# A change to a kernel

A Trainium2 kernel in raw Bass. Each change is traced through the code before it is run; then its result is given, and at the end why.

## The inputs

From the reference program:

~~~python
D_MODEL = 1024
BATCH = 1
SEQ = 256
DEPTH = 1
D_MIX = D_MODEL
D_LRU = D_MIX // 2
D_ATTN = D_MIX - D_LRU
N_LRU_BLOCKS = 8
LRU_BLOCK = D_LRU // N_LRU_BLOCKS
CONV_WIDTH = 4
LRU_C = 8.0
N_HEADS = 8
HEAD_DIM = D_ATTN // N_HEADS
MOBA_BLOCK = 256
MOBA_TOPK = 3
Q_CHUNK = 32
REL_BUCKETS = 32
REL_MAX_DIST = 128
N_GROUPS = 4
EXPERTS_PER_GROUP = 8
N_EXPERTS = N_GROUPS * EXPERTS_PER_GROUP
EXPERT_TOPK = 2
D_EXPERT = 256
MOE_ROWS = 128
LN_EPS = 1e-5
DEEPNORM_ALPHA = (2.0 * DEPTH) ** 0.25
DEEPNORM_BETA = (8.0 * DEPTH) ** -0.25
N_MOD = 6
D_IN_PROJ = 2 * D_LRU + 3 * D_ATTN
DEPTH_2 = 4
N_MIXERS = 3
N_SUB = 3
NORM_EPS = 1e-6
D_FF = 2816
MACARON_W = 0.5
N_A = (DEPTH_2 + 2) // 3
N_B = (DEPTH_2 + 1) // 3
N_C = DEPTH_2 // 3
N_A_VRES = max(N_A - 1, 0)
RW_HEAD = 64
RW_HEADS = D_MODEL // RW_HEAD
RW_DECAY_LORA = max(32, int(round(1.8 * D_MODEL ** 0.5 / 32)) * 32)
RW_AAA_LORA = max(32, int(round(1.8 * D_MODEL ** 0.5 / 32)) * 32)
RW_GN_EPS = 64e-5
MB_GROUPS = 8
def setup_inputs(seed=0):
    out = dict(first_inputs(seed))
    for name, value in second_inputs(seed + 1).items():
        if name != "x":
            out[name + "_2"] = value
    return out
def setup_inputs(seed=0):
    import zlib
    import numpy as np
    out = dict(_drawn_inputs(seed))
    spreads = {}
    factors = {'b_ada': 3.141,
     'conv_b': 7.651,
     'w_gate_a': 2.778,
     'b_gate_a': 8.0,
     'b_gate_x': 8.0,
     'norm_lru_g': 8.0,
     'norm_attn_g': 8.0,
     'b_router_group': 8.0,
     'b_router_expert': 26.595,
     'rw_w1_2': 8.0,
     'rw_w2_2': 8.0,
     'rw_a0_2': 6.151,
     'rw_k_k_2': 3.685,
     'rw_k_a_2': 3.339,
     'rw_ln_w_2': 5.434,
     'rw_ln_b_2': 8.0,
     'rw_v0_2': 64.0,
     'rw_v1_2': 21.52,
     'mb_conv_b_2': 7.457,
     'mb_D_2': 3.614,
     'mb_norm_g_2': 4.056,
     'sw_q_norm_2': 8.0,
     'sw_k_norm_2': 8.0,
     'sw_sinks_2': 64.0,
     'rw_v2_2': 8.0}
    for name, (base, spread) in spreads.items():
        noise = np.random.default_rng([zlib.crc32(name.encode()), seed]).standard_normal(out[name].shape)
        drawn = base * np.exp(spread * noise) if base else spread * noise
        out[name] = jnp.asarray(drawn.astype(out[name].dtype))
    for name, factor in factors.items():
        out[name] = (out[name] * factor).astype(out[name].dtype)
    return out
~~~

## The kernel

This version passes the check below. Parts that the changes do not touch are left out, as marked.

~~~python
from contextlib import ExitStack
import numpy as np
import concourse.bass as bass
from concourse import mybir
P = 128
SEQ = 256
D = 1024
KC = D // P
D_LRU, D_ATTN = 512, 512
HEADS_A, HEAD = 8, 64
REL_BUCKETS, REL_MAX_DIST = 32, 128
N_GROUPS, PER_GROUP = 4, 8
N_EXPERTS = N_GROUPS * PER_GROUP
D_EXPERT = 256
WINDOWS = N_GROUPS + 1
DEPTH_2, N_SUB = 4, 3
D_FF = 2816
GLU = 256
LN_EPS, NORM_EPS, GN_EPS = 1e-5, 1e-6, 64e-5
ALPHA = 2.0 ** 0.25
# ... lines 21 to 26 stand in the diff
LEVELS = 6
HALF = P // 2
F32 = mybir.dt.float32
ALU = mybir.AluOpType
ACT = mybir.ActivationFunctionType
AX = mybir.AxisListType.X
# ... lines 33 to 40 left out
def rows_padded(w):
    out = np.zeros((P, w.shape[1]), w.dtype)
    out[:w.shape[0]] = w
    return out
def glu_unit(wa, wb, wo):
    down = wo.reshape(2, P, D).transpose(1, 0, 2).reshape(P, 2 * D)
    return np.concatenate(columns_of_blocks(wa) + columns_of_blocks(wb) + [down], axis=1)
def expert_unit(w1, w3, w2):
# ... lines 49 to 54 stand in the diff
        for j in range(0, cols, P):
            plan.append(((name, j // P), k // P * min(P, cols - j)))
    blocks("w_in", D, 2 * D_LRU + 2 * D_ATTN)
    plan += [(("w_v", j), 2 * D) for j in range(2)]
    plan += [(("gate_a", 0), D_LRU), (("gate_x", 0), D_LRU)]
    blocks("w_out", D, D)
# ... lines 61 to 64 left out
    for i in range(DEPTH_2):
        for j in range(D_FF // GLU):
            plan.append(((f"ffn{i}0", j), UNIT))
        if i % 3 == 0:
# ... lines 69 to 76 left out
            blocks(f"a1{n}", D, 64)
            plan.append(((f"w2{n}", 0), D))
            plan.append(((f"a2{n}", 0), D))
            blocks(f"g1{n}", D, 160)
            plan.append(((f"g2{n}", 0), D))
            plan.append(((f"g2{n}", 1), D))
# ... lines 83 to 89 stand in the diff
            plan.append((("sw_v", 0), 2 * D))
            blocks("sw_o", D, D)
        plan.append(("unit", 0))
        for j in range(D_FF // GLU):
            plan.append(((f"ffn{i}1", j), UNIT))
    return plan
def place_weights(plan=None):
    place, fill, last = {}, [], {}
    full = True
    for key, n in plan or weight_plan():
# ... lines 100 to 111 left out
    rows, at = [], 0
    for u in range(len(fill)):
        rows.append(None if u in repeated else at)
        at += u not in repeated
    return rows, at
def weight_arrays(inp):
    out = {}
    def blocks(name, w):
        for j, a in enumerate(columns_of_blocks(w)):
            out[(name, j)] = a
# ... lines 122 to 126 left out
    for key in ("gate_a", "gate_x"):
# ... lines 128 to 143 left out
    for n in range(2):
# ... lines 145 to 147 left out
        for name, up, down in (("w", "rw_w1_2", "rw_w2_2"), ("a", "rw_a1_2", "rw_a2_2"), ("g", "rw_g1_2", "rw_g2_2")):
            blocks(f"{name}1{n}", inp[up][n])
            for j in range(0, inp[down].shape[1], P):
                w = inp[down][n, j:j + P]
                if name == "a":
                    w = np.concatenate([np.zeros_like(w), w])
# ... lines 154 to 160 stand in the diff
    k = qkv[:, q_end:k_end]
    crossed = k.reshape(D, 2, 2, HEAD)[:, :, ::-1].reshape(D, SW_KV * HEAD)
    blocks("sw_qk", np.concatenate([qkv[:, :q_end], k, crossed], axis=1))
    out[("sw_v", 0)] = columns_of_blocks(qkv[:, k_end:], 2 * P)[0]
    blocks("sw_o", inp["sw_w_o_2"][0])
    return out
# ... lines 167 to 179 left out
    place, at = {}, 0
# ... lines 181 to 188 left out
        at, n = place[name]
# ... lines 190 to 214 left out
    at, n = place["router_b"]
# ... lines 216 to 222 left out
    place, at = {}, 0
# ... lines 224 to 227 left out
def const_array():
# ... lines 229 to 231 left out
        at, n = place[name]
# ... lines 233 to 237 left out
    row, col = i[:, None] % HALF, np.arange(HALF)[None, :]
# ... lines 239 to 268 left out
        self.sem = nc.semaphore(name).__enter__()
        self.before = 0
        self.made = 0
    def count(self, n):
        self.made += n
        return n
    def at(self, k):
        return self.before + k
class Core:
    def __init__(self, nc, stream, cols_dram, consts_dram, place, fill):
        self.nc, self.stream, self.place, self.fill = nc, stream, place, fill
        self.cols_dram, self.consts_dram = cols_dram, consts_dram
        self.rows, _ = stream_rows(place, fill)
# ... lines 282 to 284 left out
        at = nc.sbuf_base
# ... lines 286 to 288 left out
        at = nc.sbuf_base
        self.bufs = sb("bufs", [P, 10, 2048])
# ... lines 291 to 295 left out
        at = nc.sbuf_base
# ... lines 297 to 300 left out
        self.mod = sb("mod", [P, 9 * KC])
# ... lines 302 to 305 left out
        self.by_token = sb("by_token", [P, 8])
        self.zeros = nc.alloc_sbuf_tensor("zeros_split", [P, 4 * P], mybir.dt.float32r)
        self.rstd = sb("rstd", [P, SEQ])
        self.small = sb("small", [P, 704])
        self.state = sb("state", [P, 2, 512])
        self.narrow = self.state[:, 0, :].rearrange("p (b t) -> p b t", b=2)
        self.psum = nc.alloc_psum_tensor("banks", [P, 8, 512], F32)
# ... lines 313 to 323 left out
    def const(self, name):
        at, n = const_plan()[0][name]
        return self.consts[:, at:at + n]
    def load_const(self, sync, name, dst):
        at, n = const_plan()[0][name]
        s = self.event("constant_loaded")
        sync.dma_start(dst, self.consts_dram[:, at:at + n]).then_inc(s.sem, s.count(16))
        sync.wait_ge(s.sem, s.made)
    def col(self, name):
        at, n = column_plan()[0][name]
        return self.cols[:, at:at + n]
    def event(self, name):
        if name not in self.names:
            self.names[name] = Event(self.nc, name)
        return self.names[name]
# ... lines 339 to 342 left out
    def load_ahead(self, sync, upto_key, upto=0, after=None):
        if upto_key:
            upto = min(len(self.fill), self.place[upto_key][0] + SLOTS)
        for u in range(self.loaded_units, upto):
            if u >= SLOTS:
                sync.wait_ge(self.freed.sem, u - SLOTS + 1)
            n = self.fill[u]
            if self.rows[u] is None:
                expert = u - self.place[("moe", N_EXPERTS)][0]
                source = self.stream[bass.ds(self.group_base + expert, 1), :, 0:n].rearrange("a p n -> p (a n)")
            else:
                source = self.stream[self.rows[u], :, 0:n]
            sync.dma_start(self.ring[:, u % SLOTS, 0:n], source)\
                .then_inc(self.loaded[u % SLOTS].sem, self.loaded[u % SLOTS].count(16))
            if after:
                after(u - SLOTS)
        self.loaded_units = max(self.loaded_units, upto)
    def weights(self, pe, key):
        unit, at, n, _ = self.place[key]
        pe.wait_ge(self.loaded[unit % SLOTS].sem, 16 * (unit // SLOTS + 1))
        return self.ring[:, unit % SLOTS, at:at + n]
    def used(self, pe, key, instruction, done=None):
        last_of_unit = self.place[key][3]
        if done:
            instruction.then_inc(done.sem, done.count(1))
            if last_of_unit:
                pe.wait_ge(done.sem, done.made)
                pe.nop().then_inc(self.freed.sem, self.freed.count(1))
        elif last_of_unit:
            instruction.then_inc(self.freed.sem, self.freed.count(1))
    def project(self, pe, key, rhs, out, done=None, kcs=KC, m=P, arrived=None):
# ... lines 374 to 383 left out
    unit, at, n, _ = core.place[key]
# ... lines 385 to 388 left out
def weight_low(core, dve, b, key, slots):
    if b < core.split_early:
        return
    high, low = core.event("w_high"), core.event("w_low")
    unit, at, n, _ = core.place[key]
    dve.wait_ge(high.sem, high.at(b + 1 - core.split_early))
    dve.tensor_tensor(core.ring_split[unit % SLOTS][:, at:at + n], core.ring[:, unit % SLOTS, at:at + n],
                      slots[b % len(slots)].bitcast(F32), ALU.subtract).then_inc(low.sem, low.count(1))
def weight_parts(core, b, key, slots, kcs=KC):
    unit, at, n, _ = core.place[key]
# ... lines 399 to 404 left out
def project_split(core, pe, b, key, slots, x, out, done, kcs=KC):
    low = core.event("w_low")
    w = weight_parts(core, b, key, slots, kcs)
    if b >= core.split_early:
        pe.wait_ge(low.sem, low.at(b + 1 - core.split_early))
    for k in range(kcs):
        last = three_products(pe, out, [part[:, k, :] for part in w], [part[:, k, :] for part in x], k == 0, k == kcs - 1)
    core.used(pe, key, last, done)
def project_first_pair(core, pe, keys, slots, x, bank, arrived, done, kcs=KC, per=1):
    low = core.event("w_low")
# ... lines 415 to 430 left out
def chain(core, eng, name):
    s = core.event(f"{name}_step")
    def link(instruction):
        instruction.then_inc(s.sem, s.count(1))
        eng.wait_ge(s.sem, s.made)
        return instruction
    return link
# ... lines 438 to 456 left out
        self.core, self.c_row = core, core.bufs[:, 3, D:2 * D]
        self.slots = [*b(7), core.bufs[:, 1, D:2 * D], core.bufs[:, 5, D:2 * D], core.state[:].rearrange("p a n -> p (a n)"),
                      *b(4), *b(5), *b(6), *b(7), *b(4), *b(5), *b(8), core.bufs[:, 3, 0:D], *b(9), *b(6)]
# ... lines 460 to 469 left out
        at = 4 * LATER_HALVES[i // 4] + i % 4
# ... lines 471 to 477 left out
        core, part = self.core, slice(at, at + KC)
        return dve.tensor_tensor(core.mod[:, part], core.mod_sums[:, part], core.col("b_ada")[:, part], ALU.add)
def first_ada_stage(core, x_in, cent, squares):
    slots = [core.bufs[:, 4 + 2 * q:6 + 2 * q, :].rearrange("p b n -> p (b n)") for q in range(3)] + [core.ring[:, 2, 0:4 * D]]
    c_row = core.bufs[:, 3, D:2 * D]
    table = core.small[:, 0:HEADS_A]
    rows = [core.bufs[:, 1 + q, :] for q in range(2)]
    buckets = core.bufs[:, 0, 0:2 * SEQ]
    bank = lambda h: core.psum[:, 4 + h % 4, :]
    with core.nc.Block() as block:
# ... lines 488 to 492 left out
        table_ready, buckets_loaded, distances, copied, stored = (
# ... lines 494 to 569 left out
def pair_sums(core, pool, squares, squared, paired, per=1, offset=0, pairs=KC // 2):
# ... lines 571 to 574 left out
def token_sums(core, pe, rows, bank, arrived, summed, n=KC, per=1, first=0):
# ... lines 576 to 582 left out
def paired_sums(core, pe, squares, bank, paired, squared, summed):
    ones = core.const("ones")[:, 0:1]
# ... lines 585 to 596 left out
        last = pe.matmul(core.psum[:, bank, 0:SEQ], core.const("ones"), rows[:, c, :], start=(c == 0), stop=(c == KC - 1))
    last.then_inc(summed.sem, summed.count(1))
def spread_tokens(core, pe, column, bank, spread, at=0):
    for t in range(2):
        last = pe.matmul(core.psum[:, bank, at + t * P:at + (t + 1) * P],
                         core.by_token[:, column + t:column + t + 1].to_broadcast([P, P]), core.const("ident"),
                         start=True, stop=True)
# ... lines 604 to 606 left out
        at = t * heads + 2 * c
        last = pe.matmul(core.psum[:, bank, at:at + 2], rows[:, c, t * P:(t + 1) * P], core.const("heads")[:, 0:P:HEAD], start=True, stop=True)
# ... lines 609 to 616 left out
def root_of_tokens(core, act, turn=0, n=2):
# ... lines 618 to 620 left out
def inverse_root_of_tokens(core, dve, bank, count, eps, turn=0, n=2):
# ... lines 622 to 627 left out
    def __init__(self, core, kind, squares, bank, eps=NORM_EPS, turn=0):
        self.core, self.kind, self.squares, self.bank, self.eps, self.turn = core, kind, squares, bank, eps, turn
# ... lines 630 to 635 left out
        core = self.core
# ... lines 637 to 671 left out
def center_stage(core, cent, squares, gain, shift, dst, mean_bank, pre=None, then=None, next_bank=6, before=None, beside=None):
# ... lines 673 to 675 left out
        after = NextNorm(core, then, squares, next_bank, turn=1) if then else None
# ... lines 677 to 750 left out
def glu_stage(core, key, n, src, residual, ada=None, shift=None, early=0, pre=None, then=None, next_key=None, ahead=None):
    nc = core.nc
    unit0 = core.place[(key, 0)][0]
    work = core.bufs[:, 8, :]
# ... lines 755 to 759 left out
    after = NextNorm(core, then, core.buf(6), 0) if then else None
    next_early = 2 if next_key else 0
    with nc.Block() as block:
        y_done = core.event("glu_down_done")
        u_high, u_low, high, low, piece_used, act_done, h_ready, h_high, h_low = (core.event(s) for s in (
# ... lines 765 to 803 left out
        def _(pe):
# ... lines 805 to 824 left out
            def first_up_products():
                for b in range(2):
                    pe.wait_ge(low.sem, low.at(b + 1))
                for k in range(KC):
                    pe.wait_ge(u_low.sem, u_low.at(k + 1))
# ... lines 830 to 833 left out
                for b in range(2, 4):
                    pe.wait_ge(low.sem, low.at(b + 1))
# ... lines 836 to 838 left out
            def down_products(j, at, last_unit=False):
                pe.wait_ge(h_low.sem, h_low.at(at))
                for f in range(2):
                    slot = (f + 1) % 3 if last_unit else (f + 2) % 3
                    number = 6 * n - 2 + f if last_unit else down_piece(at, f)
                    pe.wait_ge(low.sem, low.at(number + 1))
# ... lines 845 to 865 left out
        def _(act):
# ... lines 867 to 915 left out
            for c in range(KC):
                if shift is not None:
                    apply_shift(core, act, u_split[:, :, 0, :], src, shift, c, u_high)
                else:
                    act.activation(u_split[:, c, 0, :], src[:, c, :], ACT.Copy).then_inc(u_high.sem, u_high.count(1))
# ... lines 921 to 960 left out
        def _(dve):
            def low_part(j, b, number, slot):
                dve.wait_ge(high.sem, high.at(number + 1))
                e = nc.vector.tensor_tensor(w_split[:, slot, 1, :], piece(j, b), w_split[:, slot, 0, :].bitcast(F32), ALU.subtract)
                e.then_inc(low.sem, 1)
# ... lines 966 to 978 left out
            def freed(at):
                dve.wait_ge(low.sem, low.at(at))
# ... lines 981 to 1013 left out
            def u_low_part(c):
                dve.wait_ge(u_high.sem, u_high.at(c + 1))
# ... lines 1016 to 1020 left out
                e.then_inc(u_low.sem, u_low.count(1))
# ... lines 1022 to 1043 left out
            def next_low(b):
                next_unit = core.place[(next_key, 0)][0]
                dve.wait_ge(high.sem, high.at(6 * n + b + 1))
                nc.vector.tensor_tensor(w_split[:, b, 1, :], core.ring[:, next_unit % SLOTS, b * D:(b + 1) * D],
                                        w_split[:, b, 0, :].bitcast(F32), ALU.subtract).then_inc(low.sem, 1)
            def ahead_low(b):
# ... lines 1050 to 1052 left out
                nc.vector.tensor_tensor(core.ring_split[unit % SLOTS][:, at:at + size], core.ring[:, unit % SLOTS, at:at + size],
                                        slot.bitcast(F32), ALU.subtract).then_inc(low.sem, 1)
# ... lines 1055 to 1079 left out
            a_summed.made += n
            b_summed.made += n
            a_copied.made += n
            b_copied.made += n
            h_low.made += n
            step.made += 8 * ranges
# ... lines 1086 to 1099 stand in the diff
    raw_rows = raw[:, 0:4 * (SEQ + 3)].rearrange("p (c t) -> p c t", c=4)
    u = (core.split_buf(0), core.split_buf(9))
    slots, v_slots = core.weight_slots(8), [core.bufs_split[:, 4, :], core.bufs_split[:, 5 + 1, :]]
    keys = [("w_in", j) for j in range(16)]
    with core.nc.Block() as block:
        projected, raw_copied, u_high, u_low, convolved, summed = (
# ... lines 1106 to 1108 left out
        def pair(g):
            return core.psum[:, g, :].rearrange("p (c t) -> p c t", t=SEQ)
        def v_piece(p, low=False):
# ... lines 1112 to 1118 left out
        def _(sync):
            core.load_ahead(sync, None, SLOTS - 1)
            sync.wait_ge(u_low.sem, u_low.at(KC))
# ... lines 1122 to 1138 left out
        def _(act):
# ... lines 1140 to 1155 left out
            for p in range(2):
                unit = core.place[("w_v", p)][0]
                act.wait_ge(core.loaded[unit % SLOTS].sem, 16 * (unit // SLOTS + 1))
                if p == 0:
                    act.wait_ge(convolved.sem, convolved.at(2))
# ... lines 1161 to 1163 left out
        def _(dve):
            link = chain(core, dve, "dve")
            w = core.col("conv_w")
            def convolve(g):
                dve.wait_ge(projected.sem, projected.at(2 * g + 2))
                dve.tensor_copy(raw_rows[:, 2 * g:2 * g + 2, 3:], pair(g)).then_inc(raw_copied.sem, raw_copied.count(1))
# ... lines 1170 to 1179 left out
                last.then_inc(convolved.sem, convolved.count(1))
# ... lines 1181 to 1200 left out
def lru_stage(core, xc, y_act, out, r, i, a, th, u, bias, later):
    lam, s = core.col("lam"), core.small
    neg, pos, e, t, z, sp, c8, nc8 = (s[:, 4 * k:4 * k + 4] for k in range(8))
    with core.nc.Block() as block:
# ... lines 1205 to 1207 left out
        read = core.event("rows_read")
        @block.sync
        def _(sync):
            for t in range(2):
                for h in range(HEADS_A):
                    src = bass.AP(core.scratch.tensor, h * 2 * SEQ + (SEQ - 1) - t * P, [[HEADS_A * 2 * SEQ - 1, P], [1, SEQ]])
                    sync.dma_start(bias[:, h, t, :], src).then_inc(read.sem, read.count(16))
# ... lines 1215 to 1223 left out
        def _(act):
            act.wait_ge(small_in.sem, small_in.at(1))
            act.activation(e, neg, ACT.Exp).then_inc(small_exp.sem, small_exp.count(1))
# ... lines 1227 to 1233 left out
            for c in range(4):
                act.activation(a[:, c, :], r[:, c, :], ACT.Exp, scale=c8[:, c:c + 1])
                act.activation(th[:, c, :], r[:, c, :], ACT.Tanh, scale=nc8[:, c:c + 1]).then_inc(decays.sem, decays.count(1))
# ... lines 1237 to 1261 left out
def attention_stage(core, heads, q, k, v, bias, out, s_buf, p_buf, pt_buf, sinks=None, beside=None):
    scale = HEAD ** -0.5
# ... lines 1264 to 1266 left out
    with core.nc.Block() as block:
        scored, maxed, exped, normed, turned, turned_sb, attended, stored = (
# ... lines 1269 to 1274 left out
        def _(pe):
# ... lines 1276 to 1281 left out
            def turn(h):
                pe.wait_ge(normed.sem, normed.at(h + 1))
                if h >= 2:
                    pe.wait_ge(turned_sb.sem, turned_sb.at(h - 1))
# ... lines 1286 to 1288 left out
                last.then_inc(turned.sem, turned.count(1))
            def attend(h):
                pe.wait_ge(turned_sb.sem, turned_sb.at(h + 1))
# ... lines 1292 to 1308 left out
        def _(dve):
# ... lines 1310 to 1319 left out
            def softmax_out(h):
                dve.wait_ge(exped.sem, exped.at(h + 1))
# ... lines 1322 to 1333 left out
        def _(act):
            def exps(h):
                act.wait_ge(maxed.sem, maxed.at(h + 1))
                if h >= 2:
                    act.wait_ge(turned.sem, turned.at(h - 1))
# ... lines 1339 to 1343 left out
                e.then_inc(exped.sem, exped.count(1))
            def turned_copy(h):
                act.wait_ge(turned.sem, turned.at(h + 1))
                if h >= 2:
                    act.wait_ge(attended.sem, attended.at(h - 1))
                act.activation(pt_buf(h), bank(1, h), ACT.Copy).then_inc(turned_sb.sem, turned_sb.count(1))
# ... lines 1350 to 1363 left out
def first_output_stage(core, merged, residual, pre, later):
    y = core.psum[:, 0:4, :].rearrange("p b (c t) -> p (b c) t", t=SEQ)
    after = NextNorm(core, "mean", None, 6)
    high, low, w_slots = core.split_buf(1), core.split_buf(0), core.weight_slots(2)
    keys = [("w_out", j) for j in range(KC)]
    with core.nc.Block() as block:
        projected = core.event("projected")
        u_high, u_low = core.event("u_high"), core.event("u_low")
# ... lines 1372 to 1414 left out
def output_stage(core, key, n, rows, high, low, slots, residual, pre, next_key=None):
    y = core.psum[:, 0:4, :].rearrange("p b (c t) -> p (b c) t", t=SEQ)
    after = NextNorm(core, "root", core.buf(9), 4)
# ... lines 1418 to 1420 left out
    keys = [(key, j) for j in range(KC)]
    with core.nc.Block() as block:
        projected, w_high, w_low, u_high, u_low = (core.event(s) for s in ("projected", "w_high", "w_low", "u_high", "u_low"))
# ... lines 1424 to 1471 left out
def moe_stage(core, u, residual, gate):
# ... lines 1473 to 1479 left out
    at = 2 * n
# ... lines 1481 to 1509 left out
    turned = lambda j: core.psum[:, 2 + (j + 1) % 2, 0:SEQ]
# ... lines 1511 to 1513 left out
    after = NextNorm(core, "mean", None, 0)
# ... lines 1515 to 1531 left out
    with nc.Block() as block:
# ... lines 1533 to 1537 left out
        u_high, u_low, high, low, piece_used, act_done, h_ready, h_turned, h_high, h_low = (core.event(x) for x in (
# ... lines 1539 to 1552 left out
        def _(pe):
            ident, ones = core.const("ident"), core.const("ones")
# ... lines 1555 to 1560 left out
            def weight(number, j, b, columns):
# ... lines 1562 to 1897 left out
def first_block(core, x_in):
# ... lines 1899 to 1908 left out
    bias = core.buf(8, 2).rearrange("p (h a) t -> p h a t", h=HEADS_A)
    lru_stage(core, xc, y_act, lru_out, core.spare[:].rearrange("p (c t) -> p c t", t=SEQ), core.buf(6)[:, 0:4, :], core.buf(6)[:, 4:8, :],
              core.buf(4)[:, 0:4, :], core.buf(4)[:, 4:8, :], bias, later)
    rows = lambda x, h: x[HEAD * (h % 2):HEAD * (h % 2) + HEAD, h // 2, :]
# ... lines 1913 to 1936 left out
    center_stage(core, core.buf(1), core.buf(2), core.gain, sh2, u, 7, before=shift_sums)
# ... lines 1938 to 1941 left out
    slots, v_high_part = core.weight_slots(8), core.bufs_split[:, 3, :]
    keys = [("sw_qk", j) for j in range(12)]
    with core.nc.Block() as block:
        projected, u_high, u_low, v_high, v_low = (core.event(s) for s in ("projected", "u_high", "u_low", "v_high", "v_low"))
# ... lines 1946 to 1953 left out
        def v_piece(low=False):
# ... lines 1955 to 2044 left out
    rows = lambda x, c, h: x[HEAD * (h % 2):HEAD * (h % 2) + HEAD, c, :]
# ... lines 2046 to 2055 left out
def rwkv_wide_stage(core, n, h, dx, xs, outs, narrow_inputs, shift):
# ... lines 2057 to 2061 left out
    slots = core.weight_slots(8)
    keys = [(f"{name}{n}", j) for name in "rvk" for j in range(KC)]
    B = len(keys)
    narrow = core.narrow[0:32, 0, :]
    with core.nc.Block() as block:
        projected, evacuated, shifted, dx_ready, mixed, x_high, x_low, narrow_sums, narrow_ready, gated = (core.event(s) for s in (
            "projected", "evacuated", "norm_shifted", "dx_ready", "mixed", "x_high", "x_low", "narrow_sums", "narrow_ready", "gate_sums"))
        gate_ready, first_read, v_stored = core.event("gate_ready"), core.event("v_first_read"), core.event("v_first_stored")
        def pair(g):
            return core.psum[:, g % 6, :].rearrange("p (c t) -> p c t", t=SEQ)
# ... lines 2072 to 2217 left out
        at = RW_HEADS - 2 - 2 * c
        last = pe.matmul(out, slide[:, at:at + RW_HEADS], x[:, c, :], start=(c == 0), stop=(c == KC - 1))
# ... lines 2220 to 2223 left out
        last = pe.matmul(out[base:base + HEAD, c * SEQ:(c + 1) * SEQ],
                         core.const("ident")[0:RW_HEADS, h:h + 1].to_broadcast([RW_HEADS, HEAD]), by_head, start=True, stop=True)
    return last
def rwkv_scale_stage(core, n, h, dx, x_w, x_g, x_a, r, k, v, lw, a, g):
# ... lines 2228 to 2236 left out
    rate = -float(np.exp(-0.5))
# ... lines 2238 to 2273 left out
                    last = dve.tensor_tensor_scan(by_chunk(lw)[:, p, :], core.const("ones"), by_chunk(lw)[:, p, :], 0.0, ALU.mult, ALU.add)
# ... lines 2275 to 2419 left out
def rwkv_chunk_stage(core, r, k, v, a, b, squares, wides, tails, rest, centering):
# ... lines 2421 to 2432 left out
    state = core.state[:, 0, :].rearrange("p (c m) -> p c m", m=HEAD)
# ... lines 2434 to 2437 left out
    zeros = core.zeros
# ... lines 2439 to 2445 left out
    blocks = (lower, upper)
# ... lines 2447 to 2453 left out
    with core.nc.Block() as block:
# ... lines 2455 to 2465 left out
            def rows(x, n, g, h, half=slice(0, P)):
                return x[HEAD * (h % 2):HEAD * (h % 2) + HEAD, 4 * g + h // 2, n * P + half.start:n * P + half.stop]
# ... lines 2468 to 2655 left out
        def _(act):
            def copy(out, src, waited, count, signal):
# ... lines 2658 to 2818 left out
def rwkv_norm_stage(core, n, y, cent, squares, bonus, g, out, loads):
    values = core.small[:, 256:256 + 2 * RW_HEADS]
    pair = lambda x, q: x[:, 2 * q:2 * q + 2, :]
    with core.nc.Block() as block:
# ... lines 2823 to 2849 left out
        def _(dve):
# ... lines 2851 to 2854 left out
            def bonus_and_gate(q):
                dve.wait_ge(normed.sem, normed.at(2 * q + 2))
                dve.wait_ge(bonus_ready.sem, bonus_ready.at(q + 1))
                dve.tensor_tensor(pair(cent, q), pair(cent, q), pair(bonus, q), ALU.add).then_inc(added.sem, added.count(1))
# ... lines 2859 to 2869 left out
def rwkv(core, i):
# ... lines 2871 to 2874 left out
    rwkv_scale_stage(core, n, h, dx, x_w, x_g, x_a, r, k, v, lw, a, g)
    last_unit = core.place[(f"g2{n}", 1)][0]
    idle = [core.ring[:, u % SLOTS, :] for u in (last_unit, last_unit + 3)]
    tail = core.ring[:, (last_unit + 2) % SLOTS, core.fill[last_unit + 2]:]
    rwkv_chunk_stage(core, r, k, v, core.buf(0), a, core.buf(2), idle, [tail[:, q * 2048:(q + 1) * 2048] for q in range(2)],
                     [core.bufs[:, 1, 0:1024], core.bufs[:, 1, 1024:2048], core.spare[:]], core.small[:, 512:512 + P])
# ... lines 2881 to 2900 stand in the diff
                if g >= 7:
                    pe.wait_ge(evacuated.sem, evacuated.at(g - 6))
# ... lines 2903 to 2916 stand in the diff
                act.wait_ge(convolved.sem, convolved.at(q + 1))
                act.activation(xbc[:, 2 * q:2 * q + 2, :], xbc[:, 2 * q:2 * q + 2, :], ACT.Silu)
            def first_taps(q):
                act.wait_ge(evacuated.sem, evacuated.at(z_pairs + q + 1))
                for c in (2 * q, 2 * q + 1):
                    e = act.activation(xbc[:, c, :], raws[q % 3][:, c % 2, 0:SEQ], ACT.Identity,
# ... lines 2923 to 2929 stand in the diff
                if c in (0, 2, 4):
# ... lines 2931 to 2941 stand in the diff
                    act.wait_ge(padded.sem, padded.at(1))
# ... lines 2943 to 2949 stand in the diff
            silu(pairs - z_pairs - 1)
        @block.vector
        def _(dve):
            link = chain(core, dve, "dve")
            for q in range(3):
                last = dve.memset(raws[q][:, :, 0:3], 0.0)
            last.then_inc(padded.sem, padded.count(1))
# ... lines 2957 to 2963 left out
            w = core.col("mb_conv_w")
            def taps(q, k):
                for c in (2 * q, 2 * q + 1):
                    last = dve.scalar_tensor_tensor(xbc[:, c, :], raws[q % 3][:, c % 2, k:k + SEQ], w[:, 32 * k + c:32 * k + c + 1],
                                                    xbc[:, c, :], ALU.mult, ALU.add)
                if k < 3:
# ... lines 2970 to 2979 stand in the diff
                        taps(q, 1)
# ... lines 2981 to 3039 stand in the diff
def mamba_scan_stage(core, x, z, b, c_, x_tok, b_tok, acum, by_token, part, decay, row_part, state):
    H = MB_HEADS
    dt, ac = (by_token[:, q * 2 * H:(q + 1) * 2 * H].rearrange("p (a h) -> p a h", a=2) for q in range(2))
    weight = by_token[:, 4 * H:5 * H]
    m = part[:, 0:1024].rearrange("p (h a t) -> p h a t", h=4, a=2)
    d = decay.rearrange("p (h a t) -> p h a t", h=4, a=2)
# ... lines 3046 to 3050 left out
    with core.nc.Block() as block:
# ... lines 3052 to 3057 left out
        rows = [core.psum[:, at:at + 2, :].rearrange("p b (h a t) -> p (b h) a t", h=2, a=2) for at in (1, 6)]
        @block.tensor
        def _(pe):
# ... lines 3061 to 3111 left out
            square_sums(MB_GROUPS - 1).then_inc(summed.sem, summed.count(1))
# ... lines 3113 to 3120 left out
        def _(act):
# ... lines 3122 to 3124 left out
            def row_exps(g):
# ... lines 3126 to 3128 left out
                act.activation(cs[g % 2], rows[g % 2][:, :, 1, :], ACT.Exp).then_inc(sig["rows_exp"].sem, sig["rows_exp"].count(1))
            def decays(g):
                act.wait_ge(sig["diffs"].sem, sig["diffs"].at(g + 1))
                act.activation(d, d, ACT.Exp).then_inc(sig["decays"].sem, sig["decays"].count(1))
# ... lines 3133 to 3150 left out
        def _(dve):
# ... lines 3152 to 3212 left out
            for c in range(2 * MB_GROUPS):
                if c % 4 == 0:
                    dve.wait_ge(spread.sem, spread.at(c // 2 + 2))
                dve.scalar_tensor_tensor(x[:, c, :], x[:, c, :], core.col("mb_norm_g")[:, c:c + 1], spread_bank(c // 2), ALU.mult, ALU.mult)
    core.end_stage()
def mamba(core, i):
    u, z, x = core.buf(0), core.buf(1, 2), core.buf(3, 2)
    xbc = core.buf(3, 4)
# ... lines 3221 to 3230 stand in the diff
                 [core.bufs_split[:, q, :] for q in (5, 6, 7)], gated_residual(core), last_gain(core, i))
EARLY_RANGES = 4
def adaln_gain(core, dve, link, i, sub):
    scale = core.mod[:, (3 * sub + 1) * KC:(3 * sub + 2) * KC]
    g = core.col(f"norm_g{i}")[:, sub * KC:(sub + 1) * KC]
    if sub < 2:
# ... lines 3237 to 3241 left out
def layer_ffn(core, i, s, early, next_key=None, ahead=None):
    sub = 2 * s
    shift, gate = (core.mod[:, (3 * sub + v) * KC:(3 * sub + v + 1) * KC] for v in (0, 2))
    last = i + 1 == DEPTH_2 and s == 1
# ... lines 3246 to 3256 left out
    layer_ffn(core, i, 0, early=2 if i else 0, ahead=([(first, 0), (first, 1)], core.weight_slots(8)[0:2]))
    (rwkv, mamba, window_attention)[i % 3](core, i)
    layer_ffn(core, i, 1, early=0 if i % 3 == 1 else 3, next_key=f"ffn{i + 1}0" if i + 1 < DEPTH_2 else None)
def build(nc, place, fill, parts, stream, ada, c_rows, cols, consts, rel_bias, x_in, out):
    core = Core(nc, stream, cols, consts, place, fill)
    core.rel_bias, core.ada = rel_bias, ada
    core.c_rows = c_rows
    core.scratch = nc.dram_tensor("bias_rows", (P, HEADS_A, 2 * SEQ), F32, kind="Internal").ap()
# ... lines 3265 to 3271 left out
def kernel(**inputs):
# ... lines 3273 to 3278 left out
    weights = weight_arrays(inp)
# ... lines 3280 to 3298 left out
~~~

## The check

Each version is built for the chip and then run in the instruction-level simulator with its race detector on. The run must end, and the outputs must be finite and agree with the reference within bounds. A version can fail by a data race, a semaphore race, a deadlock, NaN or inf, wrong values, a read of memory that it has not written, or a refusal by the build. The simulator fills memory that was never written with NaN and refuses most reads of bytes that still belong to an earlier tile.

## Change 1, to the kernel above

~~~diff
--- before.py
+++ after.py
@@ -21,6 +21,7 @@
 RW_HEADS = D // HEAD
 MB_INNER, MB_GROUPS, MB_STATE, MB_HEADS = 2 * D, 8, 128, 32
 MB_CONV_DIM = MB_INNER + 2 * MB_GROUPS * MB_STATE
+MB_DT_AT = 4
 SW_Q, SW_KV = 16, 4
 NEG = -1e30
 SLOTS, UNIT = 4, 6144
@@ -49,6 +50,9 @@
     both = np.concatenate([w1, w3], axis=1)
     up = both.reshape(KC, P, 2 * D_EXPERT).transpose(1, 0, 2).reshape(P, KC * 2 * D_EXPERT)
     return np.concatenate([up, w2.reshape(2, P, D).transpose(1, 0, 2).reshape(P, 2 * D)], axis=1)
+def mamba_blocks():
+    rows = [("mb_in", j) for j in range((MB_INNER + MB_CONV_DIM) // P)]
+    return rows[:MB_DT_AT] + [("mb_dt", 0)] + rows[MB_DT_AT:]
 def weight_plan():
     plan = []
     def blocks(name, k, cols):
@@ -83,7 +87,8 @@
             plan.append(("unit", 0))
             blocks(f"o{n}", D, D)
         elif i % 3 == 1:
-            blocks("mb_in", D, 2 * MB_INNER + 2 * MB_GROUPS * MB_STATE + MB_HEADS)
+            for key in mamba_blocks():
+                plan.append((key, D))
             blocks("mb_out", MB_INNER, D)
         else:
             blocks("sw_qk", D, (SW_Q + 2 * SW_KV) * HEAD)
@@ -154,7 +159,9 @@
                 out[(f"{name}2{n}", j // P)] = rows_padded(w)
     blocks("v11", inp["rw_v1_2"][0])
     out[("v21", 0)] = rows_padded(inp["rw_v2_2"][0])
-    blocks("mb_in", inp["mb_w_in_2"][0])
+    blocks("mb_in", inp["mb_w_in_2"][0][:, :-MB_HEADS])
+    dt = inp["mb_w_in_2"][0][:, -MB_HEADS:]
+    blocks("mb_dt", np.concatenate([dt, np.zeros((D, P - MB_HEADS), np.float32)], axis=1))
     blocks("mb_out", inp["mb_w_out_2"][0])
     qkv = inp["sw_w_qkv_2"][0]
     q_end, k_end = SW_Q * HEAD, (SW_Q + SW_KV) * HEAD
@@ -1086,14 +1093,16 @@
             core.freed.made += n
     core.end_stage()
     core.split_early = len(ahead[0]) if ahead else 0
-def log1p_series(dve, link, out, e, t, z):
+def log1p_series(dve, link, out, e, t, z, beside=None):
     link(dve.tensor_scalar(t, e, 2.0, None, ALU.add))
     link(dve.reciprocal(t, t))
     link(dve.tensor_tensor(z, e, t, ALU.mult))
     link(dve.tensor_tensor(t, z, z, ALU.mult))
     link(dve.tensor_scalar(out, t, 1.0 / 17, None, ALU.mult))
-    for n in (15, 13, 11, 9, 7, 5, 3):
+    for k, n in enumerate((15, 13, 11, 9, 7, 5, 3)):
         link(dve.scalar_tensor_tensor(out, out, 1.0 / n, t, ALU.add, ALU.mult))
+        if beside:
+            beside(k)
     link(dve.scalar_tensor_tensor(out, out, 1.0, z, ALU.add, ALU.mult))
     link(dve.tensor_scalar(out, out, 2.0, None, ALU.mult))
 def first_projection_stage(core, rows, shift, raw, xc, y_act, qk, v_tok, later):
@@ -2881,20 +2890,25 @@
     rwkv_norm_stage(core, n, r, core.buf(1), core.buf(2), core.buf(3), g, core.buf(0), last_unit + SLOTS)
     output_stage(core, f"o{n}", KC, core.buf(0), core.split_buf(6), core.split_buf(0), core.weight_slots(7), gated_residual(core),
                  last_gain(core, i), f"ffn{i}1")
-def mamba_projection_stage(core, rows, shift, z, xbc, raw, dt_raw):
+def mamba_projection_stage(core, rows, shift, z, xbc, raw, work, dt, acum):
     z_pairs, pairs = MB_INNER // P // 2, (MB_INNER + MB_CONV_DIM) // P // 2
     u = (core.split_buf(7), core.split_buf(0))
     slots = core.weight_slots(8)
-    keys = [("mb_in", j) for j in range(2 * pairs)]
+    keys = mamba_blocks()
+    H = MB_HEADS
+    e, t, s, pos = (work[0:H, q * SEQ:(q + 1) * SEQ] for q in range(4))
+    a_neg = core.small[0:H, 0:1]
     raws = [raw[:, q * 2 * (SEQ + 3):(q + 1) * 2 * (SEQ + 3)].rearrange("p (c t) -> p c t", c=2) for q in range(3)]
     with core.nc.Block() as block:
-        projected, evacuated, padded, convolved, u_high, u_low, first_tap = (
-            core.event(s) for s in ("projected", "evacuated", "padded", "convolved", "u_high", "u_low", "first_tap"))
+        projected, evacuated, padded, convolved, u_high, u_low, first_tap, exp_in, exped = (
+            core.event(q) for q in ("projected", "evacuated", "padded", "convolved", "u_high", "u_low", "first_tap", "exp_in", "exped"))
         def pair(g):
             return core.psum[:, g % 7, :].rearrange("p (c t) -> p c t", t=SEQ)
+        def block_of(j):
+            return j + (j >= MB_DT_AT)
         @block.sync
         def _(sync):
-            core.load_ahead(sync, ("mb_in", 2 * pairs))
+            core.load_ahead(sync, keys[-1])
         @block.tensor
         def _(pe):
             for g in range(pairs):
@@ -2903,14 +2917,11 @@
                 if g == 0:
                     project_first_pair(core, pe, keys[0:2], slots, u, core.psum[:, 0, :], u_low, projected)
                     continue
+                if 2 * g == MB_DT_AT:
+                    project_split(core, pe, MB_DT_AT, keys[MB_DT_AT], slots, u, core.psum[:, 7, 0:SEQ], projected)
                 for c in range(2):
-                    project_split(core, pe, 2 * g + c, keys[2 * g + c], slots, u, pair(g)[:, c, :], projected)
-            w = core.weights(pe, ("mb_in", 2 * pairs)).rearrange("p (k m) -> p k m", k=KC)
-            for part in range(2):
-                for k in range(KC):
-                    last = pe.matmul(core.psum[0:MB_HEADS, 7, 0:SEQ], w[:, k, :], u[part][:, k, :].bitcast(F32),
-                                     start=(part == k == 0), stop=(part == 1 and k == KC - 1))
-            core.used(pe, ("mb_in", 2 * pairs), last, projected)
+                    b = block_of(2 * g + c)
+                    project_split(core, pe, b, keys[b], slots, u, pair(g)[:, c, :], projected)
         @block.scalar
         def _(act):
             def silu(q):
@@ -2923,7 +2934,7 @@
                                        bias=core.col("mb_conv_b")[:, c:c + 1], scale=core.col("mb_conv_w")[:, c:c + 1])
                 e.then_inc(first_tap.sem, first_tap.count(1))
             def weights(b):
-                if b < 2 * pairs:
+                if b < len(keys):
                     weight_high(core, act, b, keys[b], slots, projected)
             for c in range(KC):
                 apply_shift(core, act, u[0], rows, shift, c, u_high)
@@ -2931,11 +2942,17 @@
                     weights(c // 2)
             weights(3)
             for g in range(pairs):
-                weights(2 * g + 4)
-                act.wait_ge(projected.sem, projected.at(2 * g + 2))
+                last = block_of(2 * g + 1)
+                if 2 * g == MB_DT_AT:
+                    weights(MB_DT_AT + 4)
+                    act.wait_ge(exp_in.sem, exp_in.at(1))
+                    act.activation(a_neg, core.col("mb_A_log")[0:H, :], ACT.Exp)
+                    act.activation(e, e, ACT.Exp).then_inc(exped.sem, exped.count(1))
+                weights(last + 3)
+                act.wait_ge(projected.sem, projected.at(last + 1))
                 if g < z_pairs:
                     act.activation(z[:, 2 * g:2 * g + 2, :], pair(g), ACT.Silu).then_inc(evacuated.sem, evacuated.count(1))
-                    weights(2 * g + 5)
+                    weights(last + 4)
                     continue
                 q = g - z_pairs
                 if q == 0:
@@ -2943,7 +2960,7 @@
                 if q >= 3:
                     act.wait_ge(convolved.sem, convolved.at(q - 2))
                 act.activation(raws[q % 3][:, :, 3:], pair(g), ACT.Copy).then_inc(evacuated.sem, evacuated.count(1))
-                weights(2 * g + 5)
+                weights(last + 4)
                 first_taps(q)
                 if q >= 1:
                     silu(q - 1)
@@ -2970,10 +2987,28 @@
                     link(last)
                 else:
                     last.then_inc(convolved.sem, convolved.count(1))
-            for b in range(3, 2 * pairs + 4):
-                if b < 2 * pairs:
+            def low(b):
+                if b < len(keys):
                     weight_low(core, dve, b, keys[b], slots)
-                q, second = (b - 2 * z_pairs - 4) // 2, b % 2
+            for b in range(3, MB_DT_AT + 4):
+                low(b)
+            dve.wait_ge(projected.sem, projected.at(MB_DT_AT + 1))
+            link(dve.tensor_scalar(dt, core.psum[0:H, 7, 0:SEQ], core.col("mb_dt_bias")[0:H, :], None, ALU.add))
+            link(dve.tensor_scalar(pos, dt, 0.0, None, ALU.max))
+            dve.scalar_tensor_tensor(e, dt, -1.0, dt, ALU.mult, ALU.min).then_inc(exp_in.sem, exp_in.count(1))
+            low(MB_DT_AT + 4)
+            dve.wait_ge(exped.sem, exped.at(1))
+            log1p_series(dve, link, dt, e, t, s, lambda k: low(MB_DT_AT + 5) if k == 2 else None)
+            low(MB_DT_AT + 6)
+            link(dve.tensor_tensor(dt, dt, pos, ALU.add))
+            link(dve.tensor_scalar(t, dt, a_neg, -1.0, ALU.mult, ALU.mult))
+            for ck in range(2):
+                last = dve.tensor_tensor_scan(acum[:, ck * P:(ck + 1) * P], core.const("ones")[0:H, :], t[:, ck * P:(ck + 1) * P],
+                                              0.0, ALU.mult, ALU.add)
+            link(last)
+            for b in range(MB_DT_AT + 7, len(keys) + 4):
+                low(b)
+                q, second = divmod(b - 2 * z_pairs - 5, 2)
                 if q >= 0:
                     if not second:
                         dve.wait_ge(first_tap.sem, first_tap.at(q + 1))
@@ -2981,59 +3016,46 @@
                     else:
                         taps(q, 2)
                         taps(q, 3)
-            dve.wait_ge(projected.sem, projected.at(2 * pairs + 1))
-            dve.tensor_copy(dt_raw, core.psum[0:MB_HEADS, 7, 0:SEQ])
     core.end_stage()
-def mamba_prepare_stage(core, x, b, x_tok, b_tok, work, dt_raw, acum, by_token):
+def mamba_prepare_stage(core, x, b, x_tok, b_tok, work, dt, acum, by_token):
     H = MB_HEADS
-    rows = lambda q: work[0:H, q * SEQ:(q + 1) * SEQ]
-    e, t, s, dt, decay, pos = (rows(q) for q in range(6))
-    a_neg = core.small[0:H, 0:1]
+    decay, weight = (work[0:H, q * P:(q + 1) * P] for q in range(2))
     ident = core.const("ident")
     with core.nc.Block() as block:
-        exp_in, exped, rate, acum_ready, decay_ready, dt_tokens, turned, turned_sb, dt_weight = (core.event(q) for q in (
-            "exp_in", "exped", "rate", "acum_ready", "decay_ready", "dt_tokens", "turned", "turned_sb", "dt_weight"))
+        decay_ready, dt_tokens, turned, turned_sb, turned_too, dt_weight = (core.event(q) for q in (
+            "decay_ready", "dt_tokens", "turned", "turned_sb", "turned_too", "dt_weight"))
         groups = [(x, x_tok, ck, q) for ck in range(2) for q in range(4)] + [(b, b_tok, 0, q) for q in range(2)]
         @block.tensor
         def _(pe):
             for n, (src, dst, ck, q) in enumerate(groups):
                 if n >= 7:
-                    pe.wait_ge(turned_sb.sem, turned_sb.at(n - 6))
+                    copied = (turned_sb, turned_too)[(n - 7) % 2]
+                    pe.wait_ge(copied.sem, copied.at((n - 7) // 2 + 1))
                 for c in range(4):
                     last = pe.transpose(core.psum[:, n % 7, c * P:(c + 1) * P], src[:, 4 * q + c, ck * P:(ck + 1) * P], ident)
                 last.then_inc(turned.sem, turned.count(1))
             pe.wait_ge(dt_weight.sem, dt_weight.at(1))
-            for n, (src, ck) in enumerate(((dt, 0), (dt, 1), (acum, 0), (acum, 1), (pos, 0))):
+            for n, (src, ck) in enumerate(((dt, 0), (dt, 1), (acum, 0), (acum, 1), (weight, 0))):
                 last = pe.transpose(core.psum[:, 7, n * H:(n + 1) * H], src[:, ck * P:(ck + 1) * P], ident[0:H, 0:H])
             last.then_inc(dt_tokens.sem, dt_tokens.count(1))
         @block.scalar
         def _(act):
-            act.wait_ge(exp_in.sem, exp_in.at(1))
-            act.activation(a_neg, core.col("mb_A_log")[0:H, :], ACT.Exp)
-            act.activation(e, e, ACT.Exp).then_inc(exped.sem, exped.count(1))
-            act.wait_ge(acum_ready.sem, acum_ready.at(1))
-            act.activation(decay[:, 0:P], acum[:, 0:P], ACT.Exp, bias=acum[:, P - 1:P], scale=-1.0)\
-                .then_inc(decay_ready.sem, decay_ready.count(1))
+            act.activation(decay, acum[:, 0:P], ACT.Exp, bias=acum[:, P - 1:P], scale=-1.0).then_inc(decay_ready.sem, decay_ready.count(1))
             for n, (src, dst, ck, q) in enumerate(groups):
-                act.wait_ge(turned.sem, turned.at(n + 1))
-                act.activation(dst[:, ck, 4 * q * P:4 * (q + 1) * P], core.psum[:, n % 7, :], ACT.Copy)\
-                    .then_inc(turned_sb.sem, turned_sb.count(1))
+                if n % 2 == 0:
+                    act.wait_ge(turned.sem, turned.at(n + 1))
+                    act.activation(dst[:, ck, 4 * q * P:4 * (q + 1) * P], core.psum[:, n % 7, :], ACT.Copy)\
+                        .then_inc(turned_sb.sem, turned_sb.count(1))
         @block.vector
         def _(dve):
-            link = chain(core, dve, "dve")
-            link(dve.tensor_scalar(dt_raw, dt_raw, core.col("mb_dt_bias")[0:H, :], None, ALU.add))
-            link(dve.tensor_scalar(pos, dt_raw, 0.0, None, ALU.max))
-            dve.scalar_tensor_tensor(e, dt_raw, -1.0, dt_raw, ALU.mult, ALU.min).then_inc(exp_in.sem, exp_in.count(1))
-            dve.wait_ge(exped.sem, exped.at(1))
-            log1p_series(dve, link, dt, e, t, s)
-            link(dve.tensor_tensor(dt, dt, pos, ALU.add))
-            link(dve.tensor_scalar(t, dt, a_neg, -1.0, ALU.mult, ALU.mult))
-            for ck in range(2):
-                last = dve.tensor_tensor_scan(acum[:, ck * P:(ck + 1) * P], core.const("ones")[0:H, :], t[:, ck * P:(ck + 1) * P],
-                                              0.0, ALU.mult, ALU.add)
-            last.then_inc(acum_ready.sem, acum_ready.count(1))
-            dve.wait_ge(decay_ready.sem, decay_ready.at(1))
-            dve.tensor_tensor(pos[:, 0:P], dt[:, 0:P], decay[:, 0:P], ALU.mult).then_inc(dt_weight.sem, dt_weight.count(1))
+            for n, (src, dst, ck, q) in enumerate(groups):
+                if n % 2:
+                    dve.wait_ge(turned.sem, turned.at(n + 1))
+                    dve.tensor_copy(dst[:, ck, 4 * q * P:4 * (q + 1) * P], core.psum[:, n % 7, :])\
+                        .then_inc(turned_too.sem, turned_too.count(1))
+                if n == 3:
+                    dve.wait_ge(decay_ready.sem, decay_ready.at(1))
+                    dve.tensor_tensor(weight, dt[:, 0:P], decay, ALU.mult).then_inc(dt_weight.sem, dt_weight.count(1))
             dve.wait_ge(dt_tokens.sem, dt_tokens.at(1))
             dve.tensor_copy(by_token, core.psum[:, 7, 0:5 * H])
     core.end_stage()
@@ -3221,10 +3243,10 @@
     b, c_ = core.buf(5), core.buf(6)
     x_tok = core.bufs[:, 7:9, :]
     b_tok = core.bufs[:, 0:1, 0:1024]
-    dt_raw, acum = core.state[0:MB_HEADS, 0, 0:SEQ], core.state[0:MB_HEADS, 0, SEQ:2 * SEQ]
+    dt, acum = core.state[0:MB_HEADS, 0, 0:SEQ], core.state[0:MB_HEADS, 0, SEQ:2 * SEQ]
     by_token, state = core.state[:, 1, 0:5 * MB_HEADS], core.state[:, 1, 5 * MB_HEADS:5 * MB_HEADS + 4 * HEAD]
-    mamba_projection_stage(core, u, core.mod[:, 3 * KC:4 * KC], z, xbc, core.bufs[:, 9, :], dt_raw)
-    mamba_prepare_stage(core, x, b, x_tok, b_tok, core.bufs[:, 9, :], dt_raw, acum, by_token)
+    mamba_projection_stage(core, u, core.mod[:, 3 * KC:4 * KC], z, xbc, core.bufs[:, 9, :], core.bufs[:, 6, :], dt, acum)
+    mamba_prepare_stage(core, x, b, x_tok, b_tok, core.bufs[:, 9, :], dt, acum, by_token)
     mamba_scan_stage(core, x, z, b, c_, x_tok, b_tok, acum, by_token, core.bufs[:, 9, :], core.bufs[:, 0, 1024:2048],
                      core.spare[:, 0:512], state)
     output_stage(core, "mb_out", MB_INNER // P, x, core.split_buf(0, 2), core.split_buf(3, 2),
~~~

### Trace

1. Hunks in order.
- `MB_DT_AT = 4` and `mamba_blocks()`: 48 keys `mb_in` with `("mb_dt", 0)` at index 4.
- `weight_plan`: 49 blocks of D columns.
- `weight_arrays`: dt columns split off and zero-padded to 128.
- `log1p_series`: optional `beside(k)`.
- `mamba_projection_stage`: dt block goes to PSUM bank 7 at g = 2; softplus and scan move here; scratch in `bufs[:, 6, :]`, results in `state[:, 0]`; events `exp_in`, `exped`; block index shifts by one.
- `mamba_prepare_stage`: softplus removed; copies alternate between ScalarE (`turned_sb`) and VectorE (`turned_too`).
- `mamba`: passes buffer 6, `dt`, `acum`.

2. Do plan and arrays agree? MB_INNER = 2048 and MB_CONV_DIM = 4096, so (2048+4096)/128 = 48 `mb_in` blocks. The array `[:, :-MB_HEADS]` has 6144 columns, 48 blocks. `mb_dt` is 32 + 96 zero columns, one block of 1024 packed values. All agree.
Consumption order is `keys`, identical to plan order, so the block with `last_of_unit` is also consumed last in its unit. Counting from the start of the layer's section, six blocks fill a unit of 6144; 49 blocks are eight units plus one. The tail block then shares with `mb_out`: 1024 + 2·2048 = 5120, and a third would overflow. The old 256 + 4096 had the same pair. `load_ahead(sync, keys[-1])` reaches the same unit plus SLOTS; its highest wait asks only for units before the tail one to be freed.

3. Does the ScalarE weight order stay sequential? `weights(0..3)` come first. g=0: `last = block_of(1) = 1`, weights 4 and 5. g=1: last = 3, weights 6, 7. g=2: the extra `weights(8)`, then last = block_of(5) = 6, weights 9, 10. g=3: last = 8, weights 11, 12. g=23: last = 48, weights 51, 52, both skipped by `b < len(keys)`. No gap or repeat.
VectorE lows: 3..7, then 8, then 9 inside the series at k == 2, then 10, then 11 onward. This is the order that `low.at(b + 1 - core.split_early)` counts.

4. Can g = 2 deadlock? The body of `weight_high` and the slot count are left out. The two old calls around the wait imply block b may wait on roughly block b−3; take that.
PE runs block 4 (dt), 5, 6. VectorE does lows 3..7 first; high 7 needs block 4 finished, and block 4 needs only low 4. VectorE then waits `projected.at(5)`, which is block 4, and signals `exp_in`. ScalarE's `weights(8)` needs block 5, needing low 5, already issued. ScalarE then meets `exp_in.at(1)`. VectorE's `low(8)` needs high 8, issued before that wait. `exped` follows; `weights(9)` needs block 6, whose low 6 is done. VectorE's low 9 follows high 9. `weights(10)` needs block 7, with low 7 done. Every edge points backward.

5. Convolution indices. `z_pairs = 8`. Old q was (b−20)//2; new is `divmod(b - 2 * z_pairs - 5, 2)` = divmod(b−21, 2). b=21 gives (0,0). The range ends at 52: (15,1), so 16 pairs. At b=21 VectorE waits for `first_tap.at(1)`; ScalarE at g=8 has last = 18, issues weights 21, waits `projected.at(19)`, evacuates, issues weights 22 (about block 19; low 19 is long done), then taps. At g=11, q=3, `convolved.at(1)` is supplied after b=22, whose high came at g=8. The cycle does not form.

6. Scratch in buffer 6: who else uses it? `xbc = core.buf(3, 4)` covers buffers 3 to 6, so `e, t, s, pos` lie in xbc chunks 24..27. `first_taps(12)` writes chunk 24, after `act.wait_ge(convolved.sem, convolved.at(q - 2))` = 10, which VectorE signals long after its linked softplus. `u` uses 7 and 0, z 1 and 2, raw 9. Ordered.
Might `weight_slots(8)` hold `state`, now written early? Its body is left out, but `rwkv_wide_stage` takes the same slots while using `narrow = core.narrow[0:32, 0, :]`, a view of `state`. A slot in `state` would collide there, so the printed use speaks against it.

7. Softplus data. `dt` is linked before `pos`, and `pos` before `e`. `exped` hangs on the second activation; `a_neg` comes just before on ScalarE, which the Trainium skill's TensorE page calls strict FIFO, and VectorE reads `a_neg` only after `exped`. `out = dt` is first overwritten after `exped`, which implies that the reads by `e` are finished. Each step through `t` is linked; the skill's VectorE page says a same-engine read after write needs that semaphore. The interposed `low(9)` touches ring and slots only. Both scans write disjoint halves, and `link(last)` plus stage end cover their readers.

8. PSUM bank 7. Pairs use `g % 7`, banks 0..6. The dt matmuls write `psum[:, 7, 0:SEQ]`, and VectorE reads `psum[0:H, 7, 0:SEQ]` after block 4's increment; nothing writes it again in the stage. The operands are fp32 PSUM input, an SBUF [32,1] scalar and SBUF output, all starting at quadrant 0: legal. The three-product split replaces the old two-part product, losing only a low·low term of the kind the other blocks lose too.

9. Counts. `projected` totals 49: two from the first pair, one dt, 46 others. ScalarE's last wait is `at(49)`. `block_of(47) = 48` matches. PE's `evacuated.at(g - 6)` still counts pairs, since dt adds no evacuation.

10. Prepare stage. There are ten groups. n=7 waits `turned_sb.at(1)` (group 0, bank 0); n=8 waits `turned_too.at(1)` (group 1, bank 1); n=9 waits `turned_sb.at(2)` (group 2, bank 2). Each matches the previous reader of its bank. ScalarE takes even groups, VectorE odd; destinations are disjoint.
VectorE at n=3 waits `decay_ready`, ScalarE's first instruction, which waits on nothing. `weight` is [32,128] at buffer 9 columns 128..255, separate from `decay`; `(weight, 0)` slices 0:128, in range. `dt_weight` guards its transpose. `by_token` takes 5·32 = 160 columns in the old order, so the scan stage receives the same layout.

11. Removed waits: `acum_ready` vanishes on both sides; `exp_in` and `exped` move with both sides. `dt` and `acum` cross the stage end before prepare reads them. The one new event, `turned_too`, replaces at least as many names locally.

12. Weighing: no fault found in printed lines. The riskiest new access is the softplus scratch in buffer 6, inside xbc, closed by `convolved.at(q - 2)` before chunk 24 is written. Residual doubt is in the unseen `weight_high` and `weight_slots`. The forecast is a pass.

Verdict before the run: it passes the check (chance of passing: 88 in 100).

### Result

The version passed the check.

## Why change 1 passed

A near version read memory that it had not written, or went out of bounds:

~~~text
RuntimeError: Attempt to read data for sbuf tensor ring_split3_52 (id: 12) accessed memory that's potentially conflicting with
  - ring (line 290, 
~~~

From that version to this one:

~~~diff
--- before.py
+++ after.py
@@ -2999,6 +2999,6 @@
             low(MB_DT_AT + 4)
             dve.wait_ge(exped.sem, exped.at(1))
-            log1p_series(dve, link, dt, e, t, s, lambda n: low(MB_DT_AT + 5 + n // 4) if n % 4 == 3 else None)
-            low(MB_DT_AT + 8)
+            log1p_series(dve, link, dt, e, t, s, lambda k: low(MB_DT_AT + 5) if k == 2 else None)
+            low(MB_DT_AT + 6)
             link(dve.tensor_tensor(dt, dt, pos, ALU.add))
             link(dve.tensor_scalar(t, dt, a_neg, -1.0, ALU.mult, ALU.mult))
@@ -3007,5 +3007,5 @@
                                               0.0, ALU.mult, ALU.add)
             link(last)
-            for b in range(MB_DT_AT + 9, len(keys) + 4):
+            for b in range(MB_DT_AT + 7, len(keys) + 4):
                 low(b)
                 q, second = divmod(b - 2 * z_pairs - 5, 2)
~~~

The change splits one contiguous run of `low(b)` calls into five places, and that run could most easily break.

The order must be unbroken because `weight_low` posts a bare count: `project_split` waits `low.at(b + 1 - core.split_early)`, which says how many lows are done, not which.

Here the calls give 3 to 7, then 8, then `low(MB_DT_AT + 5) if k == 2` = 9 inside the series, `low(MB_DT_AT + 6)` = 10, and `range(MB_DT_AT + 7, len(keys) + 4)` from 11. None is missing.

The near version fired at `n % 4 == 3`. The loop over `(15, 13, 11, 9, 7, 5, 3)` has seven trips, n = 0 to 6, so only n = 3 fired, giving 9; an eighth trip would have been needed for 10. It went on with `low(MB_DT_AT + 8)` = 12 and 13 onward. Blocks 10 and 11 never got their low parts.

Low 12's increment would then meet block 10's wait, so PE would read split bytes that nobody wrote as such. The message fits: a read of `ring_split3_52` hits bytes still belonging to `ring`. It likely names block 10 or 11; it does not say which. The rule comes from the code's counting and from the message.

On a chip. No chip run of this version is shown, and a pass in the simulator leaves that open.

The trace in hindsight. The forecast was right. Step 3 decided it: "VectorE lows: 3..7, then 8, then 9 inside the series at k == 2, then 10, then 11 onward", tied to the count that the waits use. That is exactly what the near version broke. Its ScalarE list, ending in weights 51 and 52, recounts correctly, as do the 49 of step 9 and the divmod range of step 5.

Step 4 rested on a guessed wait in the unseen `weight_high`, and step 6 on the unseen `weight_slots`. The pass settles both doubts for the simulator: no deadlock and no collision with `state`.

To carry over. When a loop of counted producer calls is split up and some are hung on a callback in another loop, run that loop's real trips and list every index produced: a skipped one lets a later increment satisfy its wait.
